# S5 state-space and attention mixer, then product-key top-16 expert layer

A Trainium2 kernel in Tile, and a series of changes to it. Each change is traced through the code, then its result is given.

The kernel projects the tokens, runs the steps listed in `CFG["order"]` (an S5 scan and causal attention written as a resumable generator), multiplies the results by `w_out` and normalises. It then scores product keys, takes the top 16 per head, builds gates and applies the selected experts. The matmuls of `glu`, `out_mm`, `dense` and `v_mm` use F32R high and low parts, with `S` copying the high part and `V` or `P` subtracting; `split` makes those of the weights. Tiles of one tag share `bufs` slots, in PSUM the tags `w`, `s` and `a`, and a slot passes on only when every access of its tenant is done. Semaphores and the order of ready work are generated from the tile accesses.

## The inputs

The reference program's inputs, by name, type and shape:

~~~text
x: float32 [1, 256, 1024]
w_in: float32 [1, 1024, 2048]
ssm_a_re: float32 [1, 32, 64]
ssm_a_im: float32 [1, 32, 64]
ssm_log_dt: float32 [1, 32]
ssm_b_re: float32 [1, 32, 64, 16]
ssm_b_im: float32 [1, 32, 64, 16]
ssm_c_re: float32 [1, 32, 16, 64]
ssm_c_im: float32 [1, 32, 16, 64]
ssm_d: float32 [1, 32, 16]
ssm_w_glu: float32 [1, 512, 512]
w_out: float32 [1, 1024, 1024]
ln1_g: float32 [1, 1024]
ln1_b: float32 [1, 1024]
peer_w_q: float32 [1, 1024, 2048]
peer_sub_keys: float32 [1, 8, 2, 128, 128]
peer_u: float32 [1, 16384, 1024]
peer_v: float32 [1, 16384, 1024]
ln2_g: float32 [1, 1024]
ln2_b: float32 [1, 1024]
~~~

## The kernel

This version passes the check below. Parts that the changes do not touch are left out, as marked.

~~~python
import math
from contextlib import ExitStack
from itertools import chain
import concourse.bass as bass
import concourse.tile as tile
from concourse import mybir
F32 = mybir.dt.float32
F32R = mybir.dt.float32r
BF = mybir.dt.bfloat16
F16 = mybir.dt.float16
I32 = mybir.dt.int32
U32 = mybir.dt.uint32
AF = mybir.ActivationFunctionType
OP = mybir.AluOpType
AX = mybir.AxisListType
PSUM = bass.MemoryType.PSUM
D = 1024
T = 256
ND = D // 128
NPAIR = 16
NCH = 64
NK = 128
NHEAD = 8
TOPK = 16
LN_EPS = 1e-5
ALPHA = 2.0 ** 0.25
# ... lines 27 to 29 left out
SC = (0.5 ** (1.0 / 3.0) * 3.0 / 8.0) ** 0.2
GSC = 2.0 ** 14
MAGIC = 1.5 * 2.0 ** 23
# ... lines 33 to 35 left out
NEGBIG = -1e30
def f32(ap):
    return ap.bitcast(F32)
CFG = dict(order='zero mask u par b min q rt rot e0 v e1 k c0 c kin s0 a0 a0 s1 a0 a0 a0 o0 a1 a1 a1 a1 a1 o1 glu',
           glu='VV',
           wo='VPPPVVVV',
           post='VV',
           yt='AAAAVVVVVVVPVVVV',
           sst=0,
           late=[7],
           cp='VV')
def layer(ctx, tc, I, out, tap=None, upto=None):
    nc = tc.nc
    V, S, P, PE = nc.vector, nc.scalar, nc.gpsimd, nc.tensor
    const = ctx.enter_context(tc.tile_pool(name="const", bufs=1))
    stream = ctx.enter_context(tc.tile_pool(name="stream", bufs=1))
    RAWB, HIB, LOB = 4, 3, 3
    def load(src):
        raw = stream.tile([128, 1024], F32, tag="raw", bufs=RAWB, name="raw")
        nc.sync.dma_start(raw, src.rearrange("p a b -> p (a b)") if len(src.shape) == 3 else src)
        return raw
    def split(raw, eng=V, hi=None, lo=None):
        if hi is None:
            hi = stream.tile([128, 1024], F32R, tag="hi", bufs=HIB, name="hi")
            lo = stream.tile([128, 1024], F32R, tag="lo", bufs=LOB, name="lo")
        S.copy(hi, raw)
        eng.tensor_tensor(lo, raw, f32(hi), op=OP.subtract)
        return hi, lo
    ident = const.tile([128, 128], F32, name="ident")
    iotal = const.tile([128, TOPK, TOPK], BF, name="iotal")
    i1T = const.tile([128, T], F16, name="i1T")
    i2T = const.tile([128, T], F16, name="i2T")
    gT = const.tile([128, 2, T], F16, name="gT")
    GT = 8
    iotaq = const.tile([128, 128, 2], F16, name="iotaq")
    dram = ctx.enter_context(tc.tile_pool(name="dram", bufs=1, space=bass.MemoryType.DRAM))
    res_d = dram.tile([2, 128, D], F32, name="res_d")
    with tc.tile_pool(name="ip", bufs=1) as ip:
        di = ip.tile([128, 128], I32, name="di")
        P.iota(di, pattern=[[1, 128]], base=0, channel_multiplier=-1)
        V.tensor_scalar(ident, di, 0.0, None, op0=OP.is_equal)
        P.iota(iotaq, pattern=[[1, 128], [0, 2]], base=0, channel_multiplier=0,
               allow_small_or_imprecise_dtypes=True)
        P.iota(iotal, pattern=[[1, TOPK], [0, TOPK]], base=0, channel_multiplier=0,
               allow_small_or_imprecise_dtypes=True)
    ps = ctx.enter_context(tc.tile_pool(name="ps", bufs=1, space=PSUM))
    def pbank(shape):
        return ps.tile(shape, F32, tag="w", bufs=4, name="pw")
    def sbank(shape):
        return ps.tile(shape, F32, tag="s", bufs=2, name="psb")
    def abank(shape):
        return ps.tile(shape, F32, tag="a", bufs=2, name="pa")
    with ExitStack() as px:
        keep = px.enter_context(tc.tile_pool(name="keep", bufs=1))
        mixh = keep.tile([128, 8, T], F32R, name="mixh")
        mixl = keep.tile([128, 8, T], F32R, name="mixl")
        def wload(src, eng=V):
            return split(load(src), eng)
        with ExitStack() as mx:
            sb = mx.enter_context(tc.tile_pool(name="sb", bufs=1))
            def eng(g, i):
                return P if CFG[g][i] == "P" else V
            prm = sb.tile([128, 1088], F32, name="prm")
            xT = const.tile([128, ND, T], F32, tag="xh", name="xT")
            nc.sync.dma_start(prm[:, 0:48], I["prm"][:, 0:48])
            for q in range(4):
                nc.sync.dma_start(xT[:, 2 * q:2 * q + 2], I["xT"][:, 2 * q:2 * q + 2, :])
                if q == 0:
                    w0 = stream.tile([128, 1024], F32, tag="raw", bufs=RAWB, name="raw")
# ... lines 105 to 109 left out
            def w_in(blk, q):
                if (blk, q) in ahead:
                    return ahead[blk, q]
                t, n = (("raw", RAWB), ("hi", HIB), ("lo", LOB))[spot[0] % 3]
                spot[0] += 1
                w = stream.tile([128, 1024], F32, tag=t, bufs=n, name="w")
                nc.sync.dma_start(w, I["w_in"][blk, :, 2 * q:2 * q + 2, :].rearrange("p a b -> p (a b)"))
                return w
            U = sb.tile([128, NPAIR, 2, 32], F32, name="U")
            Uv = U.rearrange("p a b c -> p a (b c)")
            qk = sb.tile([128, 2, 4, T], F32, name="qk")
            def tokproj(blk, pt):
                for q in range(4):
                    w = w_in(blk, q)
                    for k in range(2):
                        d = 2 * q + k
                        for b in range(2):
                            PE.matmul(pt[b], xT[:, d, 128 * b:128 * b + 128],
                                      w[:, 512 * k:512 * k + 512], start=d == 0, stop=d == 7)
            def chproj(blk, scale):
                pt = [pbank([128, 2, T])[:, 0] for _ in range(4)]
                for q in range(4):
                    w = w_in(blk, q)
                    for k in range(2):
                        d = 2 * q + k
                        for m in range(4):
                            c = slice(512 * k + 128 * m, 512 * k + 128 * m + 128)
                            PE.matmul(pt[m], w[:, c], xT[:, d], start=d == 0, stop=d == 7)
                for m in range(4):
                    S.activation(qk[:, blk - 1, m], pt[m], AF.Copy, scale=scale)
            pw = sb.tile([128, 40, NPAIR], F32, name="pw")
            pi = sb.tile([128, NPAIR], I32, name="pi")
            Lam = sb.tile([128, 2, NPAIR, 4], F32, name="Lam")
            LamB = sb.tile([128, 2, NPAIR, 3], F32, name="LamB")
            nreg = [0]
            def reg():
                nreg[0] += 1
                return pw[:, nreg[0] - 1]
            def tt(a, b, op, o=None):
                o = reg() if o is None else o
                V.tensor_tensor(o, a, b, op=op)
                return o
            def mul(a, b, o=None):
                return tt(a, b, OP.mult, o)
            def ts(a, s1, op0, s2=None, op1=None, o=None):
                o = reg() if o is None else o
                if op1 is None:
                    V.tensor_scalar(o, a, s1, None, op0=op0)
                else:
                    V.tensor_scalar(o, a, s1, s2, op0=op0, op1=op1)
                return o
            def stt(a, s, b, op0, op1, o=None):
                o = reg() if o is None else o
                V.scalar_tensor_tensor(o, a, s, b, op0=op0, op1=op1)
                return o
# ... lines 165 to 200 left out
            def cmul(ar, ai, br, bi, dst=(None, None)):
                rr = mul(ar, br, o=dst[0])
                ii = mul(ai, bi, o=t0)
                rr = tt(rr, ii, OP.subtract, o=rr)
                ri = mul(ar, bi, o=dst[1])
                ir = mul(ai, br, o=t0)
                ri = tt(ri, ir, OP.add, o=ri)
                return rr, ri
            def lam(k):
                return Lam[:, 0, :, k - 1], Lam[:, 1, :, k - 1]
# ... lines 211 to 240 left out
            Bbd = sb.tile([128, 2, NPAIR, 4, 32], F32, name="Bbd")
            Cbd = sb.tile([128, 2, NPAIR, 5, 32], F32, name="Cbd")
            MinT = sb.tile([128, 2, NPAIR, 128], F32, name="MinT")
            Kin = sb.tile([128, NPAIR, 128], F32, name="Kin")
            big = [sb.tile([128, 1024], F32, name=f"big{n}") for n in range(4)]
            rot = sb.tile([128, 2, NPAIR, NCH], F32, name="rot")
            def bc(x, n):
                return x[:, :, None].to_broadcast([128, NPAIR, n])
            def powers(L, n, xr, xi, dst, k0, sg, EE, tmp):
# ... lines 250 to 252 left out
                if sg < 0:
                    nl = sb.tile([128, NPAIR, n], F32, name="nl")
# ... lines 255 to 257 left out
                for i, (a, b) in enumerate(((xr, xi), (xi, xr))):
                    E = EE[i]
# ... lines 260 to 270 left out
            def s5_b(f):
                Bc = sb.tile([128, 2, NPAIR, 16], F32, tag="Bc", name="Bc")
                bb = [b[:, :256].rearrange("p (a h) -> p a h", h=16) for b in big]
                V.tensor_tensor(bb[0], bre, bc(f[0], 16), op=OP.mult)
                V.tensor_tensor(bb[1], bim, bc(f[1], 16), op=OP.mult)
                V.tensor_tensor(Bc[:, 0], bb[0], bb[1], op=OP.subtract)
                V.tensor_tensor(bb[2], bim, bc(f[0], 16), op=OP.mult)
                V.tensor_tensor(bb[3], bre, bc(f[1], 16), op=OP.mult)
                V.tensor_tensor(Bc[:, 1], bb[2], bb[3], op=OP.add)
                for i in range(2):
                    for g, sl in enumerate(halves):
                        S.copy(Bbd[sl, i, :, 3, 16 * g:16 * g + 16], Bc[sl, i])
                powers(LamB, 3, Bc[:, 0], Bc[:, 1], Bbd, 0, 1.0, (V, V), big)
            def s5_min():
                for ri in range(2):
                    for a in range(4):
                        pt = sbank([128, 4, 128])
                        for i in range(4):
                            PE.transpose(pt[:, i], Bbd[:, ri, 4 * a + i].rearrange("p j g -> p (j g)"),
                                         ident)
                        if a % 2:
                            V.tensor_copy(MinT[:, ri, 4 * a:4 * a + 4], pt)
                        else:
                            S.copy(MinT[:, ri, 4 * a:4 * a + 4], pt)
            def s5_c0():
                for i in range(2):
                    for g, sl in enumerate(halves):
                        S.activation(Cbd[sl, i, :, 0, 16 * g:16 * g + 16], (cre, cim)[i][sl],
                                     AF.Copy, scale=-1.0 if i else 1.0)
            def s5_c():
                tmp = [sb.tile([128, 1024], F32, tag=t, name="cp") for t in ("yT", "dU")]
                powers(Lam, 4, cre, cim, Cbd, 1, -1.0, (eng("cp", 0), eng("cp", 1)), tmp)
            def s5_rot():
                n = 1
                while n < NCH:
                    wr, wi = rot[:, 0, :, n - 1:n], rot[:, 1, :, n - 1:n]
                    a = [b[:, :NPAIR * n].rearrange("p (a h) -> p a h", h=n) for b in big]
                    w = [x.to_broadcast([128, NPAIR, n]) for x in (wr, wi)]
                    src = [rot[:, i, :, 0:n] for i in range(2)]
                    V.tensor_tensor(a[0], src[0], w[0], op=OP.mult)
                    V.tensor_tensor(a[1], src[1], w[1], op=OP.mult)
                    V.tensor_tensor(rot[:, 0, :, n:2 * n], a[0], a[1], op=OP.subtract)
                    V.tensor_tensor(a[2], src[0], w[1], op=OP.mult)
                    V.tensor_tensor(a[3], src[1], w[0], op=OP.mult)
                    V.tensor_tensor(rot[:, 1, :, n:2 * n], a[2], a[3], op=OP.add)
                    n *= 2
            Rt = sb.tile([128, NPAIR, NCH], F32, name="Rt")
            def s5_rt(r4):
                S.copy(Rt[:, :, 1:], bc(r4, NCH - 1))
            def s5_kin():
                Dd = sb.tile([128, 2, T], F32, tag="prob", bufs=2, name="Dd")
# ... lines 322 to 341 left out
            def s5_e(h):
                e = [(sbank, abank)[h]([128, 8, NCH]) for _ in range(2)]
                for ri in range(2):
                    for a in range(8):
                        PE.matmul(e[ri][:, a], MinT[:, ri, 8 * h + a], Uv[:, 8 * h + a],
                                  start=True, stop=True)
                return e
            def s5_scan(h, e, Sst):
                er, ei = e
                sl = slice(8 * h, 8 * h + 8)
                c_, s_ = rot[:, 0, sl], rot[:, 1, sl]
                V.tensor_tensor(b4[0][:, sl], er, c_, op=OP.mult)
                V.tensor_tensor(b4[1][:, sl], ei, s_, op=OP.mult)
                V.tensor_tensor(b4[0][:, sl], b4[0][:, sl], b4[1][:, sl], op=OP.add)
                V.tensor_tensor(b4[2][:, sl], ei, c_, op=OP.mult)
                V.tensor_tensor(b4[3][:, sl], er, s_, op=OP.mult)
                V.tensor_tensor(b4[2][:, sl], b4[2][:, sl], b4[3][:, sl], op=OP.subtract)
                fl = slice(512 * h, 512 * h + 512)
                for d in (1, 3):
                    V.tensor_tensor_scan(big[d][:, fl], Rt.rearrange("p a c -> p (a c)")[:, fl],
                                         big[d - 1][:, fl], 0.0, op0=OP.mult, op1=OP.add)
                zr, zi = b4[1][:, sl], b4[3][:, sl]
                E = CFG["post"][h]
                V.tensor_tensor(b4[0][:, sl], zr, c_, op=OP.mult)
                V.tensor_tensor(b4[2][:, sl], zi, s_, op=OP.mult)
                V.tensor_tensor(Sst[:, 0, sl, 1:], b4[0][:, sl], b4[2][:, sl], op=OP.subtract)
                E = P if E == "P" else V
                x = b4[0][:, sl] if E is V else zx[:, 0, sl]
                y = b4[2][:, sl] if E is V else zx[:, 1, sl]
                E.tensor_tensor(x, zr, s_, op=OP.mult)
                E.tensor_tensor(y, zi, c_, op=OP.mult)
                E.tensor_tensor(Sst[:, 1, sl, 1:], x, y, op=OP.add)
            def s5_out(h, Sst, yT):
# ... lines 375 to 382 left out
                Y = big[0].rearrange("p (k q b c) -> p k q b c", q=4, b=2, c=32)
# ... lines 384 to 390 left out
            def glu(yT):
                yv = yT.rearrange("p k b j c -> p k (b j c)")
                yh = sb.tile([128, 4, T], F32R, tag="big2", name="yh")
                yl = sb.tile([128, 4, T], F32R, tag="big3", name="yl")
                for h in range(2):
                    sl = slice(2 * h, 2 * h + 2)
                    S.copy(yh[:, sl], yv[:, sl])
                    V.tensor_sub(yl[:, sl], yv[:, sl], f32(yh[:, sl]))
                W = [wload(I["w_glu"][:, 2 * i:2 * i + 2, :], eng("glu", i)) for i in range(2)]
                for m in range(4):
                    pt = sbank([128, 2, T])[:, 0]
                    for k in range(4):
                        hi, lo = W[k // 2]
                        c = slice(512 * (k % 2) + 128 * m, 512 * (k % 2) + 128 * m + 128)
                        PE.matmul(pt, hi[:, c], yh[:, k], start=k == 0, stop=False)
                        PE.matmul(pt, hi[:, c], yl[:, k], start=False, stop=False)
                        PE.matmul(pt, lo[:, c], yh[:, k], start=False, stop=k == 3)
                    sg = big[1][:, 256 * m:256 * m + 256]
                    S.activation(sg, pt, AF.Tanh, scale=0.5)
                    V.scalar_tensor_tensor(sg, sg, 1.0, yv[:, m], op0=OP.add, op1=OP.mult)
                    S.activation(mixh[:, m], sg, AF.Copy, scale=0.5)
                    V.scalar_tensor_tensor(mixl[:, m], sg, 0.5, f32(mixh[:, m]), op0=OP.mult,
                                           op1=OP.subtract)
            mb = sb.tile([128, 128], BF, name="mb")
            identb = sb.tile([128, 128], BF, name="identb")
            def masks():
                pq = sb.tile([128, 1], F32, name="pq")
                kp = sb.tile([128, 4, 32], F32, name="kp")
                P.iota(kp, pattern=[[1, 4], [4, 32]], base=0, channel_multiplier=0,
                       allow_small_or_imprecise_dtypes=True)
                for j in range(4):
                    P.iota(pq[32 * j:32 * j + 32], pattern=[[0, 1]], base=j, channel_multiplier=4,
                           allow_small_or_imprecise_dtypes=True)
                V.tensor_scalar(mb, kp.rearrange("p j c -> p (j c)"), pq, NEGBIG,
                                op0=OP.is_gt, op1=OP.mult)
                V.tensor_copy(identb, ident)
            rs = sb.tile([128, 2, 8], F32, name="rs")
            def attend(b, vn):
                nk = b + 1
                w = 128 * nk
                po = pbank([128, 8, 64])
                for n in range(4):
                    heads = [4 * (n // 2) + n % 2 + 2 * i for i in range(2)]
                    r = slice(64 * (n % 2), 64 * (n % 2) + 64)
                    pt = pbank([128, 2, T])
                    for i, h in enumerate(heads):
                        for kb in range(nk):
                            o = pt[:, i, 128 * kb:128 * kb + 128]
                            PE.matmul(o, qk[r, 0, h // 2, 128 * b:128 * b + 128],
                                      qk[r, 1, h // 2, 128 * kb:128 * kb + 128],
                                      start=True, stop=kb != b)
                            if kb == b:
                                PE.matmul(o, identb, mb, start=False, stop=True)
                    mx_ = sb.tile([128, 2], F32, tag="mx", bufs=2, name="mx_")
                    V.tensor_reduce(mx_, pt[:, :, :w], axis=AX.X, op=OP.max, negate=True)
                    p = sb.tile([128, 2, T], F32, tag="prob", bufs=2, name="p")
                    for i, h in enumerate(heads):
                        S.activation(p[:, i, :w], pt[:, i, :w], AF.Exp, bias=mx_[:, i:i + 1],
                                     accum_out=rs[:, b, h:h + 1])
                    pp = abank([128, 2, T])
                    for i in range(2):
                        for kb in range(nk):
                            PE.transpose(pp[:, i, 128 * kb:128 * kb + 128],
                                         p[:, i, 128 * kb:128 * kb + 128], ident)
                    pT = sb.tile([128, 2, T], F32, tag="pT", bufs=2, name="pT")
                    S.copy(pT[:, :, :w], pp[:, :, :w])
                    for i, h in enumerate(heads):
                        for kb in range(nk):
                            PE.matmul(po[:, h], pT[:, i, 128 * kb:128 * kb + 128],
                                      vn[:, kb, 64 * h:64 * h + 64],
                                      start=kb == 0, stop=kb == nk - 1)
                    yield
                ri = sb.tile([128, 8], F32, tag="ri", bufs=2, name="ri")
                V.reciprocal(ri, rs[:, b])
                att = sb.tile([128, 512], F32, tag="Bc", bufs=1, name="att")
                V.tensor_tensor(att.rearrange("p (h d) -> p h d", d=64), po,
                                ri[:, :, None].to_broadcast([128, 8, 64]), op=OP.mult)
                pt = pbank([128, 4, 128])
                for k in range(4):
                    PE.transpose(pt[:, k], att[:, 128 * k:128 * k + 128], ident)
                tk = slice(128 * b, 128 * b + 128)
                S.copy(mixh[:, 4:, tk], pt)
                V.tensor_sub(mixl[:, 4:, tk], pt, f32(mixh[:, 4:, tk]))
            M = {}
            zx = sb.tile([128, 2, NPAIR, NCH], F32, tag="zx", name="zx") if "P" in CFG["post"] else None
            def do(w):
                if w == "zero":
                    V.memset(Bbd, 0.0)
                    P.memset(Cbd, 0.0)
                    P.memset(Kin, 0.0)
                    P.memset(Rt[:, :, 0:1], 0.0)
                elif w == "u":
                    pu = [abank([128, 512]) for _ in range(2)]
                    tokproj(0, pu)
                    for b in range(2):
                        V.transpose(U[:, :, b, :], pu[b].rearrange("p (a g) -> p a g", g=32))
                elif w == "q":
                    chproj(1, 0.125)
                elif w == "k":
                    chproj(2, 1.0)
                elif w == "v":
                    pv = [sbank([128, 512]) for _ in range(2)]
                    tokproj(3, pv)
                    M["v"] = vn = sb.tile([128, 2, 512], F32, tag="vn", name="vn")
                    for b in range(2):
                        S.copy(vn[:, b], pv[b])
                elif w == "par":
                    M["p"] = s5_params()
                elif w == "b":
                    s5_b(M["p"][0])
                elif w == "c0":
                    s5_c0()
                elif w == "c":
                    s5_c()
                elif w == "rt":
                    s5_rt(M["p"][1])
                elif w == "rot":
                    s5_rot()
                elif w == "min":
                    s5_min()
                elif w == "kin":
                    s5_kin()
                elif w in ("e0", "e1"):
                    M[w] = s5_e(int(w[1]))
                elif w in ("s0", "s1"):
                    if "S" not in M:
                        M["S"] = sb.tile([128, 2, NPAIR, NCH + 1], F32, tag="Sst" if CFG["sst"] else "Bbd", name="Sst")
                        P.memset(M["S"][:, :, :, 0:1], 0.0)
                    s5_scan(int(w[1]), M["e" + w[1]], M["S"])
                elif w in ("o0", "o1"):
                    if "y" not in M:
                        M["y"] = sb.tile([128, 4, 2, 4, 32], F32, tag="yT", name="yT")
                    s5_out(int(w[1]), M["S"], M["y"])
                elif w == "mask":
                    masks()
                elif w in ("a0", "a1"):
                    if w not in M:
                        M[w] = attend(int(w[1]), M["v"])
                    next(M[w], None)
                elif w == "glu":
                    glu(M["y"])
                else:
                    raise ValueError(w)
            for w in CFG["order"].split():
                do(w)
            if tap:
                tap("U", U); tap("yT", M["y"]); tap("qk", qk); tap("Sst", M["S"]); tap("mixh", f32(mixh))
            po = [[pbank([128, 512]) for _ in range(2)] for _ in range(2)]
            LATE = CFG["late"]
            W3 = sb.tile([128, 4, 1024], F32R, tag="MinT", name="W3")
            def out_mm(b, k, w, cs=(0, 1)):
                tk = slice(128 * b, 128 * b + 128)
                hi, lo = w
                for j, (x, y) in enumerate(((mixh, hi), (mixl, hi), (mixh, lo))):
                    for c in cs:
                        PE.matmul(po[b][c], x[:, k, tk], y[:, 512 * c:512 * c + 512],
                                  start=k == 4 and j == 0, stop=k == 3 and j == 2)
            W = {}
            for k in (4, 5, 6, 7):
                if k in LATE:
                    r = W3[:, 2 * (k - 6):2 * (k - 6) + 2]
                    W[k] = split(load(I["w_out"][:, k, :]), eng("wo", k), r[:, 0], r[:, 1])
                else:
                    W[k] = wload(I["w_out"][:, k, :], eng("wo", k))
                for b in range(1 if k in LATE else 2):
                    out_mm(b, k, W[k])
            for k in range(2):
                W[k] = wload(I["w_out"][:, k, :], eng("wo", k))
            W2 = sb.tile([128, 4, 1024], F32R, tag="Bbd", name="W2")
            for k in range(2):
                W[2 + k] = split(load(I["w_out"][:, 2 + k, :]), eng("wo", 2 + k), W2[:, 2 * k], W2[:, 2 * k + 1])
            gz = sb.tile([128, 4, D], F32, tag="Cbd", name="gz")
            g1 = gz[:, 0:2]
            for i, n in enumerate(("ln1_g", "ln1_b")):
                nc.sync.dma_start(g1[:, i], I[n].to_broadcast([128, D]))
            h1b = sb.tile([128, 2, D], F32, tag="rot", name="h1b")
            xh = const.tile([128, ND, T], F32R, tag="xh", name="xh")
            xl = const.tile([128, ND, T], F32R, tag="xl", name="xl")
            st = {}
            def ln_stats(b):
                xn = load(I["xn"][b])
                z = gz[:, 2 + b]
                for c in range(2):
                    V.scalar_tensor_tensor(z[:, 512 * c:512 * c + 512], xn[:, 512 * c:512 * c + 512],
                                           ALPHA, po[b][c], op0=OP.mult, op1=OP.add)
                st[b] = norm_stats(nc, sb, z)
            def ln_apply(b):
                mean, nstd = st[b]
                z, h1 = gz[:, 2 + b], h1b[:, b]
                for c in range(2):
                    cs = slice(512 * c, 512 * c + 512)
                    S.activation(h1[:, cs], z[:, cs], AF.Identity, bias=mean, scale=-1.0)
                    P.tensor_tensor(h1[:, cs], h1[:, cs], g1[:, 0, cs], op=OP.mult)
                for c in range(2):
                    cs = slice(512 * c, 512 * c + 512)
                    V.scalar_tensor_tensor(h1[:, cs], h1[:, cs], nstd, g1[:, 1, cs], op0=OP.mult,
                                           op1=OP.add)
                    pt = st[b, c] = sbank([128, 4, 128])
                    for i in range(4):
                        k = 4 * c + i
                        PE.transpose(pt[:, i], h1[:, 128 * k:128 * k + 128], ident)
                    S.copy(xh[:, 4 * c:4 * c + 4, 128 * b:128 * b + 128], pt)
                nc.sync.dma_start(res_d[b], h1)
                if tap:
                    tap(f"h1_{b}", h1)
            def ln_low(b):
                for c in range(2):
                    o = slice(4 * c, 4 * c + 4), slice(128 * b, 128 * b + 128)
                    V.tensor_sub(xl[:, o[0], o[1]], st[b, c], f32(xh[:, o[0], o[1]]))
            for k in range(4):
                out_mm(0, k, W[k])
            ln_stats(0)
# ... lines 603 to 607 left out
            ln_low(0)
            ln_apply(1)
            ln_low(1)
    if upto == 'mixer':
        return
    actp = ctx.enter_context(tc.tile_pool(name="actp", bufs=1))
    HALF = NK // 2
    act = [None, None]
    act[0] = actp.tile([128, HALF, T], F32, tag="a0", name="act0")
    with ExitStack() as rx:
        sb = rx.enter_context(tc.tile_pool(name="rt", bufs=1))
        sco = sb.tile([128, 2, 16, NK], F32, name="sco")
        tops = [sb.tile([128, 16, TOPK], F32, tag="tops", bufs=2, name="tops") for _ in range(2)]
        topi = [sb.tile([128, 16, TOPK], U32, tag="topi", bufs=2, name="topi") for _ in range(2)]
        def top16(vals, idx, src, n, tag):
            tmp = sb.tile([128, n], F32, tag=tag, bufs=2, name="tmp")
            V.max(vals[:, 0:8], src)
            V.max_index(idx[:, 0:8], vals[:, 0:8], src)
            V.match_replace(tmp, vals[:, 0:8], src, -3.0e38)
            V.max(vals[:, 8:16], tmp)
            V.max_index(idx[:, 8:16], vals[:, 8:16], tmp)
        EARLY = 16
        PACE = lambda i: 1
        keys = sb.tile([128, 16, NK], F32, name="keys")
        nc.sync.dma_start(keys, I["keys"])
        def scores(hc, qT):
            for b in range(2):
                pss = pbank([128, NK])
                PE.matmul(pss, qT[:, 128 * b:128 * b + 128], keys[:, hc], start=True, stop=True)
                S.copy(sco[:, b, hc], pss)
                if hc < EARLY:
                    top16(tops[b][:, hc], topi[b][:, hc], sco[:, b, hc], NK, "t1")
        late = None
        for hc in range(16):
            hi, lo = split(load(I["w_q"][hc]), P if hc in (0, 1, 2) or hc % 4 == 3 else V)
            pt = abank([128, 2, T])[:, 0]
            dense(PE, pt, hi, lo, xh, xl, xl if hc == 0 else lo)
            qT = sb.tile([128, T], F32, tag="qT", bufs=2, name="qT")
            S.copy(qT, pt)
            if late:
                scores(*late)
            late = hc, qT
        scores(*late)
        if tap:
            tap("sco", sco)
        def u_pair(i):
            pt = sbank([128, 2, T])
            for r in range(2):
                hi, lo = split(load(I["u"][i + r]), P if r else V)
                dense(PE, pt[:, r], hi, lo, xh, xl)
            S.activation(act[0][:, i:i + 2], pt, AF.Gelu_apprx_tanh)
        gn = sb.tile([128, 2, 128], F32, name="gn")
        i1n = sb.tile([128, 2, 128], F32, name="i1n")
        i2n = sb.tile([128, 2, 128], F32, name="i2n")
        def route(b):
            for hc in range(EARLY, 16):
                yield top16(tops[b][:, hc], topi[b][:, hc], sco[:, b, hc], NK, "t1")
            topf = sb.tile([128, 16, TOPK], BF, tag="topf", bufs=1, name="topf")
            V.tensor_copy(topf, topi[b])
            cand = sb.tile([128, 8, 16, 16], F32, tag="c0", bufs=1, name="cand")
            tv = tops[b].rearrange("p (h c) k -> p h c k", c=2)
            fv = topf.rearrange("p (h c) k -> p h c k", c=2)
            sh = [128, 8, 16, 16]
            yield V.tensor_tensor(cand, tv[:, :, 0, :, None].to_broadcast(sh),
                                  tv[:, :, 1, None, :].to_broadcast(sh), op=OP.add)
            best = sb.tile([128, 8, 16], F32, tag="best", bufs=1, name="best")
            pos = sb.tile([128, 8, 16], U32, tag="pos", bufs=1, name="pos")
            for h in range(8):
                yield top16(best[:, h], pos[:, h], cand[:, h].rearrange("p a b -> p (a b)"), 256, "t2")
            ab = sb.tile([128, 2, 8, 16], U32, tag="ab", bufs=1, name="ab")
            abf = sb.tile([128, 2, 8, 16], BF, tag="abf", bufs=1, name="abf")
            V.tensor_scalar(ab[:, 0], pos, 4, None, op0=OP.logical_shift_right)
            V.tensor_scalar(ab[:, 1], pos, 15, None, op0=OP.bitwise_and)
            yield V.tensor_copy(abf, ab)
            for c, dst in ((0, i1n), (1, i2n)):
                eq = sb.tile(sh, BF, tag="c1", bufs=1, name="eq")
                yield V.tensor_tensor(eq, abf[:, c, :, None, :].to_broadcast(sh),
                                      iotal[:, None].to_broadcast(sh), op=OP.is_equal)
                yield V.tensor_tensor(eq, eq, fv[:, :, c, :, None].to_broadcast(sh), op=OP.mult)
                for n in (8, 4, 2):
                    V.tensor_tensor(eq[:, :, 0:n], eq[:, :, 0:n], eq[:, :, n:2 * n], op=OP.add)
                yield V.tensor_tensor(dst[:, b].rearrange("p (h k) -> p h k", k=16), eq[:, :, 0],
                                      eq[:, :, 1], op=OP.add)
            df = sb.tile([128, 8, 16], F32, tag="df", bufs=1, name="df")
            V.tensor_tensor(df, best, best[:, :, 0:1].to_broadcast([128, 8, 16]), op=OP.subtract)
            S.activation(df, df, AF.Exp)
            yield
            sm = sb.tile([128, 8], F32, tag="sm", bufs=1, name="sm")
            V.tensor_reduce(sm, df, axis=AX.X, op=OP.add)
            V.reciprocal(sm, sm)
            yield V.tensor_tensor(gn[:, b].rearrange("p (h k) -> p h k", k=16), df,
                                  sm[:, :, None].to_broadcast([128, 8, 16]), op=OP.mult)
            pt = sbank([128, 3, 128])
            for i, s in enumerate((i1n, i2n, gn)):
                PE.transpose(pt[:, i], s[:, b], ident)
            sl = slice(128 * b, 128 * b + 128)
            V.tensor_copy(i1T[:, sl], pt[:, 0])
            V.tensor_copy(i2T[:, sl], pt[:, 1])
            gr = sb.tile([128, 128], F32, tag="gr", bufs=1, name="gr")
            V.tensor_scalar(gr, pt[:, 2], GSC, None, op0=OP.mult)
            V.tensor_copy(gT[:, 0, sl], gr)
            yield V.tensor_sub(gT[:, 1, sl], gr, gT[:, 0, sl])
            if tap:
                tap(f"i1n{b}", i1n[:, b]); tap(f"gn{b}", gn[:, b])
# ... lines 712 to 718 left out
    actp1 = ctx.enter_context(tc.tile_pool(name="actp1", bufs=1))
    act[1] = actp1.tile([128, HALF, T], F32, tag="a1", name="act1")
    with tc.tile_pool(name="gk", bufs=1) as gk:
        def gates(t0, done):
            t = slice(t0, t0 + GT)
            sh = [128, GT // 2, 128, 2]
            o1 = gk.tile(sh, F16, tag="o1", bufs=2, name="o1")
            eq = gk.tile(sh, F16, tag="eq", bufs=1, name="eq")
            o2 = gk.tile([128, 2] + sh[1:], F16, tag="o2", bufs=2, name="o2")
            io = iotaq[:, None].to_broadcast(sh)
            def over(x):
                return x.rearrange("p (a b) -> p a b", b=2)[:, :, None, :].to_broadcast(sh)
# ... lines 731 to 750 left out
        def spread(n, total, done):
            return min(total, -(-total * (n + 1) // done))
        made = 0
        for n in range(HALF // 2):
# ... lines 755 to 768 left out
            raw = gk.tile([128, 2, T], F32, tag="ga", bufs=2, name="ga")
            S.activation(raw[:, :, :m1], pt[:, :, :m1], AF.Gelu_apprx_tanh)
            P.tensor_tensor(a[:, :, :m1], a[:, :, :m1], raw[:, :, :m1], op=OP.mult)
    wk = ctx.enter_context(tc.tile_pool(name="wk", bufs=1))
    acc = [[pbank([128, 512]) for _ in range(2)] for _ in range(2)]
    def v_split(half, i, own=None):
        hi, lo, wh, wl = own or (None, None) + tuple(
            wk.tile([128, T], F32R, tag=t, bufs=2, name=t) for t in ("wh", "wl"))
        hi, lo = split(load(I["v"][half * HALF + i]), V, hi, lo)
        S.copy(wh, act[half][:, i])
        V.tensor_sub(wl, act[half][:, i], f32(wh))
        return hi, lo, wh, wl
    def v_mm(b, t, first, last, cs=(0, 1)):
        hi, lo, wh, wl = t
        tk = slice(128 * b, 128 * b + 128)
        for j, (x, w) in enumerate(((wh, hi), (wl, hi), (wh, lo))):
            for c in cs:
                PE.matmul(acc[b][c], x[:, tk], w[:, 512 * c:512 * c + 512],
                          start=first and j == 0, stop=last and j == 2)
    def v_tile(half, i):
        t = v_split(half, i)
        for b in range(2):
            v_mm(b, t, half == 0 and i == 0, False)
    for i in range(HALF):
        v_tile(0, i)
    tail = actp.tile([128, HALF, T], F32, tag="a0", name="tail")
# ... lines 795 to 798 left out
    LAST = 4
    for i in range(HALF - LAST):
        v_tile(1, i)
    xs = [const.tile([128, 2, 1024], F32R, tag=t, name="vx") for t in ("xh", "xl")]
    last = [v_split(1, HALF - LAST + i, None if i < 2 else
                    (xs[0][:, i - 2], xs[1][:, i - 2]) + tuple(
                        wk.tile([128, T], F32R, tag=t, bufs=2, name="wx") for t in ("wx", "wy")))
            for i in range(LAST)]
    st = {}
    def ln_stats(b):
        z = tl[:, 4 + 2 * b]
        for c in range(2):
            V.scalar_tensor_tensor(z[:, 512 * c:512 * c + 512], tl[:, 2 + b, 512 * c:512 * c + 512],
                                   ALPHA, acc[b][c], op0=OP.mult, op1=OP.add)
        st[b] = norm_stats(nc, wk, z)
    def ln_apply(b):
        z, y = tl[:, 4 + 2 * b], tl[:, 5 + 2 * b]
        mean, nstd = st[b]
        parts = ((("PP", 0, 512), ("PP", 512, D)), (("VV", 0, 384), ("VV", 384, 768), ("PP", 768, D)))[b]
        for e, lo, hi in parts:
            c = slice(lo, hi)
            S.activation(y[:, c], z[:, c], AF.Identity, bias=mean, scale=-1.0)
            (P if e[0] == "P" else V).tensor_tensor(y[:, c], y[:, c], tl[:, 0, c], op=OP.mult)
        for e, lo, hi in parts:
            c = slice(lo, hi)
            if e[1] == "V":
                V.scalar_tensor_tensor(y[:, c], y[:, c], nstd, tl[:, 1, c], op0=OP.mult, op1=OP.add)
            else:
                S.activation(y[:, c], y[:, c], AF.Copy, scale=nstd)
                P.tensor_tensor(y[:, c], y[:, c], tl[:, 1, c], op=OP.add)
            nc.sync.dma_start(out[b, :, c], y[:, c])
# ... lines 830 to 837 left out
    ln_apply(1)
def dense(PE, pt, hi, lo, xh, xl, last=None, beside=None):
    order = [(hi, xh), (hi, xl), (lo, xh)]
    if last is xl:
        order = [(hi, xh), (lo, xh), (hi, xl)]
    for n, (w, x) in enumerate(order):
        for d in range(ND):
            PE.matmul(pt, w[:, 128 * d:128 * d + 128], x[:, d], start=n == 0 and d == 0,
                      stop=n == 2 and d == ND - 1)
            if beside is not None and d % 4 == 3:
                next(beside, None)
def norm_stats(nc, pool, z):
    V = nc.vector
    st = pool.tile([128, 2, 6], F32, tag="st", bufs=2, name="st")
    for c in range(2):
        V.bn_stats(st[:, c], z[:, 512 * c:512 * c + 512])
    mv = pool.tile([128, 2], F32, tag="mv", bufs=2, name="mv")
    V.bn_aggr(mv, st)
    w = pool.tile([128, 6], F32, tag="nw", bufs=2, name="w")
    wi = pool.tile([128, 1], I32, tag="nwi", bufs=2, name="wi")
# ... lines 858 to 867 left out
def layout(inp):
    import numpy as np
    A = {k: np.asarray(v) for k, v in inp.items()}
# ... lines 871 to 882 left out
    def gp(a):
        return a.reshape(NPAIR, 128).T
# ... lines 885 to 896 left out
def kernel(**inputs):
# ... lines 898 to 902 left out
    args = {k: nc.dram_tensor("in_" + k, a.shape, mybir.dt.from_np(a.dtype), kind="ExternalInput").ap()
            for k, a in arrays.items()}
    out = nc.dram_tensor("out_0", (2, 128, D), F32, kind="ExternalOutput").ap()
# ... lines 906 to 913 left out
~~~

## The check

Each version is built for the chip and then run in the instruction-level simulator with its race detector on. The run must end, and the outputs must be finite and agree with the reference within bounds. A version can fail by a data race (a PSUM bank conflict among them), a semaphore race, a deadlock, NaN or inf, wrong values, a read of memory that it has not written, or a refusal by the build. The simulator fills memory that was never written with NaN and refuses most reads of bytes that still belong to an earlier tile. Tile gives a tile its slot at its first write; tiles of one tag take their slots in the order in which the code first writes them, while other ready work may be reordered; a deadlock over slots is found when the kernel is built.

## Change 1, to the kernel above

~~~diff
--- before.py
+++ after.py
@@ -535,6 +535,10 @@
                 do(w)
             if tap:
                 tap("U", U); tap("yT", M["y"]); tap("qk", qk); tap("Sst", M["S"]); tap("mixh", f32(mixh))
+            P.iota(iotaq, pattern=[[1, 128], [0, 2]], base=0, channel_multiplier=0,
+                   allow_small_or_imprecise_dtypes=True)
+            P.iota(iotal, pattern=[[1, TOPK], [0, TOPK]], base=0, channel_multiplier=0,
+                   allow_small_or_imprecise_dtypes=True)
             po = [[pbank([128, 512]) for _ in range(2)] for _ in range(2)]
             LATE = CFG["late"]
             W3 = sb.tile([128, 4, 1024], F32R, tag="MinT", name="W3")
@@ -549,16 +553,17 @@
             for k in (4, 5, 6, 7):
                 if k in LATE:
                     r = W3[:, 2 * (k - 6):2 * (k - 6) + 2]
-                    W[k] = split(load(I["w_out"][:, k, :]), eng("wo", k), r[:, 0], r[:, 1])
+                    W[k] = split(load(I["w_out"][:, k, :]), V, r[:, 0], r[:, 1])
                 else:
-                    W[k] = wload(I["w_out"][:, k, :], eng("wo", k))
+                    W[k] = wload(I["w_out"][:, k, :])
                 for b in range(1 if k in LATE else 2):
                     out_mm(b, k, W[k])
-            for k in range(2):
-                W[k] = wload(I["w_out"][:, k, :], eng("wo", k))
+            for k, t in enumerate(("Kin", "qk")):
+                r = sb.tile([128, 2, 1024], F32R, tag=t, name="W0")
+                W[k] = split(load(I["w_out"][:, k, :]), V, r[:, 0], r[:, 1])
             W2 = sb.tile([128, 4, 1024], F32R, tag="Bbd", name="W2")
             for k in range(2):
-                W[2 + k] = split(load(I["w_out"][:, 2 + k, :]), eng("wo", 2 + k), W2[:, 2 * k], W2[:, 2 * k + 1])
+                W[2 + k] = split(load(I["w_out"][:, 2 + k, :]), V, W2[:, 2 * k], W2[:, 2 * k + 1])
             gz = sb.tile([128, 4, D], F32, tag="Cbd", name="gz")
             g1 = gz[:, 0:2]
             for i, n in enumerate(("ln1_g", "ln1_b")):
~~~

The change fills `iotaq` and `iotal` again after the mixer steps, does every `w_out` subtraction on `V`, and puts `W[0]` and `W[1]` in the slots of `Kin` and `qk`. Two things are to be checked: whether the last reads of `Kin` and `qk` precede the first writes of the `W0` tiles, and whether `iotaq` and `iotal` hold their original values wherever they are later read.

`Kin` and `qk` hold 2048 words per partition, 16 × 128 and 2 × 4 × 256, the size of `[128, 2, 1024]`. Every step that uses them is issued by `for w in CFG["order"].split():`; the printed reads of `qk` there are the score matmuls of `attend`. The `W0` tiles are first written by `split` below that loop, and the printed code after the loop names neither old tile except in the optional `tap` line, which stands ahead of that `split`. A slot passes on only after its tenant's last access, and no step of the loop consumes a `w_out` tile, so the wait runs one way. `r[:, 0]` and `r[:, 1]` are the `[128, 1024]` halves that `out_mm` slices by 512.

The new `P.iota` calls repeat the pattern, base and multiplier of the first pair on the same tiles. `iotaq` again holds 0 to 127, each twice, and `iotal` 0 to 15, each sixteen times; F16 and BF hold these exactly. The printed readers, in `gates` and `route`, come later and are ordered behind the second write. `V` computes the same difference as `P`.

Verdict: it passes the check.

Result: the version passed the check.

## Change 2, to the kernel above

~~~diff
--- before.py
+++ after.py
@@ -36,7 +36,7 @@
 NEGBIG = -1e30
 def f32(ap):
     return ap.bitcast(F32)
-CFG = dict(order='zero mask u par b min q rt rot e0 v e1 k c0 c kin s0 a0 a0 s1 a0 a0 a0 o0 a1 a1 a1 a1 a1 o1 glu',
+CFG = dict(order='zero mask u par b min q rt rot e0 v e1 k c0 s0 c kin s1 a0 a0 a0 a0 o0 a1 a1 a1 a1 o1 glu',
            glu='VV',
            wo='VPPPVVVV',
            post='VV',
~~~

The change reorders the steps in `CFG["order"]`, moving `s0` ahead of `c` and `kin` and listing `a0` and `a1` four times each. Two things are to be checked: whether every read of `Bbd` can finish before `Sst` takes its slot, and whether the listed steps resume each `attend` generator often enough to run all its code, including the writes of `mixh` and `mixl`.

The printed reads of `Bbd` are the transposes of `s5_min`, in step `min`, ahead of `s0`. The first write of `Sst` is `P.memset(M["S"][:, :, :, 0:1], 0.0)`, and it receives the slot only when every access of `Bbd` is done. An earlier `s0` can hold `Sst` back but cannot overwrite `Bbd`.

`attend` loops `for n in range(4)` and ends each trip with `yield`. Each of the first four `next(M[w], None)` calls runs one trip: the first call stops at the `yield` of n = 0 and the fourth at the `yield` of n = 3. The code below the loop, from `V.reciprocal(ri, rs[:, b])` to `S.copy(mixh[:, 4:, tk], pt)` and the write of `mixl[:, 4:, tk]`, needs a fifth call. The order lists `a0` four times and `a1` four times, so neither generator gets there.

`glu` writes `mixh[:, m]` for m = 0 to 3 only. The output product starts with k = 4, where `out_mm` takes `x[:, k, tk]` from `mixh` first. No instruction has written plane 4, so the matmul reads unwritten memory.

Verdict: it reads memory that it has not written, or goes out of bounds.

Result: the version read memory that it had not written, or went out of bounds.

~~~text
RuntimeError: Attempt to read data for sbuf tensor mixh_85 (id: 13) accessed memory that's uninitialized
~~~

## Change 3, on top of change 1

~~~diff
--- before.py
+++ after.py
@@ -36,12 +36,10 @@
 NEGBIG = -1e30
 def f32(ap):
     return ap.bitcast(F32)
-CFG = dict(order='zero mask u par b min q rt rot e0 v e1 k c0 c kin s0 a0 a0 s1 a0 a0 a0 o0 a1 a1 a1 a1 a1 o1 glu',
+CFG = dict(order='mask zero u par b min q rt rot k e0 e1 s0 a0 a0 a0 a0 s1 a1 a1 a1 a1 v c0 c kin p0 o0 p1 o1 glu',
            glu='VV',
-           wo='VPPPVVVV',
            post='VV',
            yt='AAAAVVVVVVVPVVVV',
-           sst=0,
            late=[7],
            cp='VV')
 def layer(ctx, tc, I, out, tap=None, upto=None):
@@ -74,10 +72,6 @@
         di = ip.tile([128, 128], I32, name="di")
         P.iota(di, pattern=[[1, 128]], base=0, channel_multiplier=-1)
         V.tensor_scalar(ident, di, 0.0, None, op0=OP.is_equal)
-        P.iota(iotaq, pattern=[[1, 128], [0, 2]], base=0, channel_multiplier=0,
-               allow_small_or_imprecise_dtypes=True)
-        P.iota(iotal, pattern=[[1, TOPK], [0, TOPK]], base=0, channel_multiplier=0,
-               allow_small_or_imprecise_dtypes=True)
     ps = ctx.enter_context(tc.tile_pool(name="ps", bufs=1, space=PSUM))
     def pbank(shape):
         return ps.tile(shape, F32, tag="w", bufs=4, name="pw")
@@ -288,10 +282,7 @@
                         for i in range(4):
                             PE.transpose(pt[:, i], Bbd[:, ri, 4 * a + i].rearrange("p j g -> p (j g)"),
                                          ident)
-                        if a % 2:
-                            V.tensor_copy(MinT[:, ri, 4 * a:4 * a + 4], pt)
-                        else:
-                            S.copy(MinT[:, ri, 4 * a:4 * a + 4], pt)
+                        S.copy(MinT[:, ri, 4 * a:4 * a + 4], pt)
             def s5_c0():
                 for i in range(2):
                     for g, sl in enumerate(halves):
@@ -425,10 +416,11 @@
                                 op0=OP.is_gt, op1=OP.mult)
                 V.tensor_copy(identb, ident)
             rs = sb.tile([128, 2, 8], F32, name="rs")
-            def attend(b, vn):
+            pTs = [sb.tile([128, 4, 2, 128], F32, name="pT0"),
+                   const.tile([128, 4, 2, T], F32, tag="xl", name="pT1")]
+            def attend(b):
                 nk = b + 1
                 w = 128 * nk
-                po = pbank([128, 8, 64])
                 for n in range(4):
                     heads = [4 * (n // 2) + n % 2 + 2 * i for i in range(2)]
                     r = slice(64 * (n % 2), 64 * (n % 2) + 64)
@@ -452,14 +444,16 @@
                         for kb in range(nk):
                             PE.transpose(pp[:, i, 128 * kb:128 * kb + 128],
                                          p[:, i, 128 * kb:128 * kb + 128], ident)
-                    pT = sb.tile([128, 2, T], F32, tag="pT", bufs=2, name="pT")
-                    S.copy(pT[:, :, :w], pp[:, :, :w])
-                    for i, h in enumerate(heads):
-                        for kb in range(nk):
-                            PE.matmul(po[:, h], pT[:, i, 128 * kb:128 * kb + 128],
-                                      vn[:, kb, 64 * h:64 * h + 64],
-                                      start=kb == 0, stop=kb == nk - 1)
+                    S.copy(pTs[b][:, n], pp[:, :, :w])
                     yield
+            def values(b, vn):
+                po = pbank([128, 8, 64])
+                for n in range(4):
+                    for i in range(2):
+                        h = 4 * (n // 2) + n % 2 + 2 * i
+                        for kb in range(b + 1):
+                            PE.matmul(po[:, h], pTs[b][:, n, i, 128 * kb:128 * kb + 128],
+                                      vn[:, kb, 64 * h:64 * h + 64], start=kb == 0, stop=kb == b)
                 ri = sb.tile([128, 8], F32, tag="ri", bufs=2, name="ri")
                 V.reciprocal(ri, rs[:, b])
                 att = sb.tile([128, 512], F32, tag="Bc", bufs=1, name="att")
@@ -477,8 +471,9 @@
                 if w == "zero":
                     V.memset(Bbd, 0.0)
                     P.memset(Cbd, 0.0)
-                    P.memset(Kin, 0.0)
                     P.memset(Rt[:, :, 0:1], 0.0)
+                    S.activation(Kin, ident[:, None, :].to_broadcast([128, NPAIR, 128]), AF.Copy,
+                                 scale=0.0)
                 elif w == "u":
                     pu = [abank([128, 512]) for _ in range(2)]
                     tokproj(0, pu)
@@ -514,7 +509,7 @@
                     M[w] = s5_e(int(w[1]))
                 elif w in ("s0", "s1"):
                     if "S" not in M:
-                        M["S"] = sb.tile([128, 2, NPAIR, NCH + 1], F32, tag="Sst" if CFG["sst"] else "Bbd", name="Sst")
+                        M["S"] = sb.tile([128, 2, NPAIR, NCH + 1], F32, tag="MinT", name="Sst")
                         P.memset(M["S"][:, :, :, 0:1], 0.0)
                     s5_scan(int(w[1]), M["e" + w[1]], M["S"])
                 elif w in ("o0", "o1"):
@@ -525,8 +520,10 @@
                     masks()
                 elif w in ("a0", "a1"):
                     if w not in M:
-                        M[w] = attend(int(w[1]), M["v"])
-                    next(M[w], None)
+                        M[w] = attend(int(w[1]))
+                    next(M[w])
+                elif w in ("p0", "p1"):
+                    values(int(w[1]), M["v"])
                 elif w == "glu":
                     glu(M["y"])
                 else:
@@ -568,12 +565,15 @@
             g1 = gz[:, 0:2]
             for i, n in enumerate(("ln1_g", "ln1_b")):
                 nc.sync.dma_start(g1[:, i], I[n].to_broadcast([128, D]))
+            ng = sb.tile([128, D], F32, tag="Rt", name="ng")
+            S.activation(ng, g1[:, 0], AF.Copy, scale=-1.0)
             h1b = sb.tile([128, 2, D], F32, tag="rot", name="h1b")
             xh = const.tile([128, ND, T], F32R, tag="xh", name="xh")
             xl = const.tile([128, ND, T], F32R, tag="xl", name="xl")
             st = {}
             def ln_stats(b):
-                xn = load(I["xn"][b])
+                xn = sb.tile([128, D], F32, tag=("vn", "pT0")[b], name="xn")
+                nc.sync.dma_start(xn, I["xn"][b])
                 z = gz[:, 2 + b]
                 for c in range(2):
                     V.scalar_tensor_tensor(z[:, 512 * c:512 * c + 512], xn[:, 512 * c:512 * c + 512],
@@ -584,6 +584,10 @@
                 z, h1 = gz[:, 2 + b], h1b[:, b]
                 for c in range(2):
                     cs = slice(512 * c, 512 * c + 512)
+                    if b:
+                        V.scalar_tensor_tensor(h1[:, cs], z[:, cs], mean, ng[:, cs],
+                                               op0=OP.subtract, op1=OP.mult)
+                        continue
                     S.activation(h1[:, cs], z[:, cs], AF.Identity, bias=mean, scale=-1.0)
                     P.tensor_tensor(h1[:, cs], h1[:, cs], g1[:, 0, cs], op=OP.mult)
                 for c in range(2):
~~~

The change splits attention into `attend` and `values`, reorders the steps, and gives `Sst`, `pT1`, `xn` and `ng` slots of other tiles. Two things are to be checked: whether `attend` can obtain `abank` slots for `pp` while the `e1` tiles await `s1`, and whether the earlier tiles of tags `MinT`, `Rt`, `vn` and `pT0` are fully read before their new tenants are written.

`abank` has `bufs=2`, and `s5_e` with `h` = 1 fills both slots. The eight `pp` tiles follow in the same tag, and the four `a0` steps stand before `s1`. The last reads of the `e1` tiles are the four products of `er` and `ei` with `rot` in `s5_scan`. Their inputs are finished by steps `rot` and `e1`, and nothing in them comes from `attend`. They are ready work and go ahead while the transposes into `pp` wait; both slots then free. The one `yield` is reached four times and each step is listed four times, so `next(M[w])` never runs out.

`MinT` is read by the matmuls of `e0` and `e1`, both before `s0` first writes `Sst`; `W3` follows after `o1`. The printed readers of `Rt` are the scans of `s0` and `s1`, of `vn` the steps `p0` and `p1`, of `pT0` step `p0`. `ng` and both `xn` tiles, 1024 words like their predecessors, are written after the loop, and no step reads them. With `ng` = −g, (z − mean) · `ng` equals (mean − z) · g.

Verdict: it passes the check.

Result: the version passed the check.

## Change 4, on top of change 3

~~~diff
--- before.py
+++ after.py
@@ -605,7 +605,7 @@
             def ln_low(b):
                 for c in range(2):
                     o = slice(4 * c, 4 * c + 4), slice(128 * b, 128 * b + 128)
-                    V.tensor_sub(xl[:, o[0], o[1]], st[b, c], f32(xh[:, o[0], o[1]]))
+                    st["low"] = V.tensor_sub(xl[:, o[0], o[1]], st[b, c], f32(xh[:, o[0], o[1]]))
             for k in range(4):
                 out_mm(0, k, W[k])
             ln_stats(0)
@@ -617,6 +617,7 @@
             ln_low(0)
             ln_apply(1)
             ln_low(1)
+            normed = st["low"]
     if upto == 'mixer':
         return
     actp = ctx.enter_context(tc.tile_pool(name="actp", bufs=1))
@@ -648,7 +649,8 @@
                     top16(tops[b][:, hc], topi[b][:, hc], sco[:, b, hc], NK, "t1")
         late = None
         for hc in range(16):
-            hi, lo = split(load(I["w_q"][hc]), P if hc in (0, 1, 2) or hc % 4 == 3 else V)
+            with tc.issue_after(normed.ins) if hc == 2 else ExitStack():
+                hi, lo = split(load(I["w_q"][hc]), P if hc % 4 == 3 else V)
             pt = abank([128, 2, T])[:, 0]
             dense(PE, pt, hi, lo, xh, xl, xl if hc == 0 else lo)
             qT = sb.tile([128, T], F32, tag="qT", bufs=2, name="qT")
@@ -671,24 +673,38 @@
         def route(b):
             for hc in range(EARLY, 16):
                 yield top16(tops[b][:, hc], topi[b][:, hc], sco[:, b, hc], NK, "t1")
-            topf = sb.tile([128, 16, TOPK], BF, tag="topf", bufs=1, name="topf")
-            V.tensor_copy(topf, topi[b])
-            cand = sb.tile([128, 8, 16, 16], F32, tag="c0", bufs=1, name="cand")
+            cand = sb.tile([128, 8, 64], F32, tag="c0", bufs=1, name="cand")
             tv = tops[b].rearrange("p (h c) k -> p h c k", c=2)
-            fv = topf.rearrange("p (h c) k -> p h c k", c=2)
-            sh = [128, 8, 16, 16]
-            yield V.tensor_tensor(cand, tv[:, :, 0, :, None].to_broadcast(sh),
-                                  tv[:, :, 1, None, :].to_broadcast(sh), op=OP.add)
+            iv = topi[b].rearrange("p (h c) k -> p h c k", c=2)
+            for n, (i0, i1, w, o) in enumerate(((0, 1, 16, 0), (1, 4, 8, 16), (4, 8, 4, 40), (8, 16, 1, 56))):
+                sh = [128, 8, i1 - i0, w]
+                at = V.tensor_tensor(cand[:, :, o:o + (i1 - i0) * w].rearrange("p h (i j) -> p h i j", j=w),
+                                     tv[:, :, 0, i0:i1, None].to_broadcast(sh),
+                                     tv[:, :, 1, None, 0:w].to_broadcast(sh), op=OP.add)
+            yield at
             best = sb.tile([128, 8, 16], F32, tag="best", bufs=1, name="best")
             pos = sb.tile([128, 8, 16], U32, tag="pos", bufs=1, name="pos")
             for h in range(8):
-                yield top16(best[:, h], pos[:, h], cand[:, h].rearrange("p a b -> p (a b)"), 256, "t2")
+                yield top16(best[:, h], pos[:, h], cand[:, h], 64, "t2")
             ab = sb.tile([128, 2, 8, 16], U32, tag="ab", bufs=1, name="ab")
             abf = sb.tile([128, 2, 8, 16], BF, tag="abf", bufs=1, name="abf")
-            V.tensor_scalar(ab[:, 0], pos, 4, None, op0=OP.logical_shift_right)
-            V.tensor_scalar(ab[:, 1], pos, 15, None, op0=OP.bitwise_and)
-            yield V.tensor_copy(abf, ab)
+            w0, w1 = (sb.tile([128, 8, 16], BF, tag=t, bufs=1, name=t) for t in ("w0", "w1"))
+            V.tensor_scalar(ab[:, 0], pos, 3, None, op0=OP.logical_shift_right)
+            V.tensor_scalar(ab[:, 1], pos, 2, None, op0=OP.logical_shift_right)
+            V.tensor_scalar(w0, ab[:, 0], 1.0, 0.0, op0=OP.subtract, op1=OP.max)
+            V.scalar_tensor_tensor(w1, ab[:, 1], 6.0, w0, op0=OP.subtract, op1=OP.max)
+            row = abf[:, 0]
+            yield V.scalar_tensor_tensor(row, pos, 48.0, w1, op0=OP.subtract, op1=OP.max)
+            V.tensor_scalar(w0, row, 8.0, 8.0, op0=OP.mult, op1=OP.add)
+            V.scalar_tensor_tensor(w0, row, 16.0, w0, op0=OP.mult, op1=OP.min)
+            V.tensor_scalar(w1, row, 4.0, 24.0, op0=OP.mult, op1=OP.add)
+            V.tensor_tensor(w0, w0, w1, op=OP.min)
+            V.scalar_tensor_tensor(w0, row, 48.0, w0, op0=OP.add, op1=OP.min)
+            yield V.tensor_tensor(abf[:, 1], pos, w0, op=OP.subtract)
+            sh = [128, 8, 16, 16]
             for c, dst in ((0, i1n), (1, i2n)):
+                fv = sb.tile(sh, BF, tag="fv", bufs=2, name="fv")
+                S.copy(fv, iv[:, :, c, :, None].to_broadcast(sh))
                 eq = sb.tile(sh, BF, tag="c1", bufs=1, name="eq")
                 yield V.tensor_tensor(eq, abf[:, c, :, None, :].to_broadcast(sh),
                                       iotal[:, None].to_broadcast(sh), op=OP.is_equal)
~~~

The change packs `cand` into 64 sums per head, decodes `pos` arithmetically, makes `fv` a full-shape tile, and orders one `w_q` split after `normed`. Two things are to be checked: whether the arithmetic on `pos` recovers the row and column of every packed position, and whether the product of `eq` and `fv[:, :, c, :, None]` pairs each rank with its own key index.

`row` is the maximum of 0, (`pos` >> 3) − 1, (`pos` >> 2) − 6 and `pos` − 48, which gives 0 for positions 0 to 15, 1 to 3 in blocks of eight up to 39, 4 to 7 in blocks of four up to 55, and 8 to 15 above. The minimum of 16·row, 8·row + 8, 4·row + 24 and row + 48 is the first position of that row, so `abf` holds the right row and column.

`S.copy(fv, iv[:, :, c, :, None].to_broadcast(sh))` fills a tile with axes head, list position, rank; list `c` is already chosen, and the value is constant along rank. The multiply still reads `fv[:, :, c, :, None]`. Its third index now selects list position `c`, and the axis it keeps is rank. Every element of the broadcast is therefore the index at position `c` of list `c`.

`eq` has a single one per rank, so the sum gives that same number for all 16 ranks. `i1n` repeats the first key of list 0 and `i2n` the second key of list 1. The shapes agree, so the build accepts it and, for each token, all of a head's gates select one and the same pair.

Verdict: it gives wrong values.

Result: the version gave wrong values.

~~~text
output 0 (1, 256, 1024): relative error 2.940e-01 (under 2e-2 is asked for); farthest at (0, 127, 495): -0.8919669389724731 for -19.008943557739258
~~~

## Change 5, on top of change 3

~~~diff
--- before.py
+++ after.py
@@ -572,8 +572,7 @@
             xl = const.tile([128, ND, T], F32R, tag="xl", name="xl")
             st = {}
             def ln_stats(b):
-                xn = sb.tile([128, D], F32, tag=("vn", "pT0")[b], name="xn")
-                nc.sync.dma_start(xn, I["xn"][b])
+                xn = load(I["xn"][b])
                 z = gz[:, 2 + b]
                 for c in range(2):
                     V.scalar_tensor_tensor(z[:, 512 * c:512 * c + 512], xn[:, 512 * c:512 * c + 512],
@@ -584,10 +583,6 @@
                 z, h1 = gz[:, 2 + b], h1b[:, b]
                 for c in range(2):
                     cs = slice(512 * c, 512 * c + 512)
-                    if b:
-                        V.scalar_tensor_tensor(h1[:, cs], z[:, cs], mean, ng[:, cs],
-                                               op0=OP.subtract, op1=OP.mult)
-                        continue
                     S.activation(h1[:, cs], z[:, cs], AF.Identity, bias=mean, scale=-1.0)
                     P.tensor_tensor(h1[:, cs], h1[:, cs], g1[:, 0, cs], op=OP.mult)
                 for c in range(2):
@@ -605,7 +600,7 @@
             def ln_low(b):
                 for c in range(2):
                     o = slice(4 * c, 4 * c + 4), slice(128 * b, 128 * b + 128)
-                    V.tensor_sub(xl[:, o[0], o[1]], st[b, c], f32(xh[:, o[0], o[1]]))
+                    st["low"] = V.tensor_sub(xl[:, o[0], o[1]], st[b, c], f32(xh[:, o[0], o[1]]))
             for k in range(4):
                 out_mm(0, k, W[k])
             ln_stats(0)
@@ -617,6 +612,7 @@
             ln_low(0)
             ln_apply(1)
             ln_low(1)
+            normed = st["low"]
     if upto == 'mixer':
         return
     actp = ctx.enter_context(tc.tile_pool(name="actp", bufs=1))
@@ -648,7 +644,8 @@
                     top16(tops[b][:, hc], topi[b][:, hc], sco[:, b, hc], NK, "t1")
         late = None
         for hc in range(16):
-            hi, lo = split(load(I["w_q"][hc]), P if hc in (0, 1, 2) or hc % 4 == 3 else V)
+            with tc.issue_after(normed.ins) if hc == 2 else ExitStack():
+                hi, lo = split(load(I["w_q"][hc]), P if hc % 4 == 3 else V)
             pt = abank([128, 2, T])[:, 0]
             dense(PE, pt, hi, lo, xh, xl, xl if hc == 0 else lo)
             qT = sb.tile([128, T], F32, tag="qT", bufs=2, name="qT")
~~~

The change loads `xn` through `load` again, computes the centring and the gain product of both `ln_apply` blocks on `S` and `P`, and orders the `V` work of one `w_q` split after `normed`. Two things are to be checked: whether the `raw` slots taken by `xn` are released without waiting on later loads, and whether `normed` can complete without depending on the `hc == 2` split placed behind it by `tc.issue_after`.

Tag `raw` has `RAWB` = 4 slots and, after the loads of the mixer steps, serves in code order the eight `w_out` loads, the `xn` loads and the `w_q` loads. An `xn` tile is read by the two `V.scalar_tensor_tensor` calls of `ln_stats`, together with `po[b][c]`. That sum closes with `stop=k == 3 and j == 2`, from products of `mixh` and `mixl` with `w_out` tiles whose loads all precede `xn`. The `w_q` loads wait behind `xn`; its release needs none of them.

`normed` is the final `V.tensor_sub` of `ln_low(1)`. It reads `st[1, 1]` and `xh`, which come from `z` through `S.activation`, `P.tensor_tensor`, `V.scalar_tensor_tensor`, the transposes and `S.copy`. The two `sbank` slots behind the `st` tiles free after `ln_low(0)`, and the `xl` slot frees after `p1` reads `pT1`. No `w_q` tile enters this chain. `tc.issue_after(normed.ins)` adds an edge from the `V` subtraction at `hc` = 2 back to `normed` only, so no circle forms. `ng` is still written but read by nothing, and both blocks form (mean − z) · g.

Verdict: it passes the check.

Result: the version passed the check.
